# A change to a kernel

A Trainium2 kernel in Tile. Each change is traced through the code before it is run; then its result is given, and at the end why.

## The inputs

From the reference program:

~~~python
D_MODEL = 1024
BATCH = 1
SEQ = 512
DEPTH = 1
N_MIXERS = 4
CHUNK = 64
CONV_K = 5
PLE_DIM = 256
GDN_QK_HEADS = 8
GDN_V_HEADS = 16
GDN_HEAD_DIM = 128
GDN_KEY_WIDTH = GDN_QK_HEADS * GDN_HEAD_DIM
GDN_VAL_WIDTH = GDN_V_HEADS * GDN_HEAD_DIM
GDN_CONV_CH = 2 * GDN_KEY_WIDTH + GDN_VAL_WIDTH
GDN_IN = GDN_CONV_CH + GDN_VAL_WIDTH + 4 * GDN_V_HEADS
M2_D_INNER = 2 * D_MODEL
M2_HEAD_DIM = 64
M2_HEADS = M2_D_INNER // M2_HEAD_DIM
M2_GROUPS = 4
M2_HEADS_PER_GROUP = M2_HEADS // M2_GROUPS
M2_STATE = 128
M2_CONV_CH = M2_D_INNER + 2 * M2_GROUPS * M2_STATE
M2_IN = M2_D_INNER + M2_CONV_CH + 2 * M2_HEADS
HG_EXPAND = 128
HG_HEADS = D_MODEL // HG_EXPAND
HG_WIDTH = HG_HEADS * HG_EXPAND
HG_IN = 5 * HG_WIDTH
GLA_HEADS = 4
GLA_KEY_WIDTH = D_MODEL // 2
GLA_VAL_WIDTH = D_MODEL
GLA_K = GLA_KEY_WIDTH // GLA_HEADS
GLA_V = GLA_VAL_WIDTH // GLA_HEADS
GLA_GATE_RANK = 16
GLA_GATE_TEMP = 16.0
GLA_IN = 2 * GLA_KEY_WIDTH + 2 * GLA_VAL_WIDTH + 2 * GLA_GATE_RANK
~~~

The reference program's inputs, by name, type and shape:

~~~text
x: float32 [1, 512, 1024]
p: float32 [1, 1, 512, 256]
gdn_w_in: float32 [1, 1024, 6208]
gdn_conv_w: float32 [1, 5, 4096]
gdn_a_log: float32 [1, 2, 16]
gdn_dt_bias: float32 [1, 2, 16]
gdn_norm_w: float32 [1, 128]
gdn_w_out: float32 [1, 2048, 1024]
m2_w_in: float32 [0, 1024, 5184]
m2_conv_w: float32 [0, 5, 3072]
m2_conv_b: float32 [0, 3072]
m2_a_log: float32 [0, 2, 32]
m2_dt_bias: float32 [0, 2, 32]
m2_d: float32 [0, 32]
m2_norm_w: float32 [0, 2048]
m2_w_out: float32 [0, 2048, 1024]
hg_w_in: float32 [0, 1024, 5120]
hg_lb_logits: float32 [1, 1024]
hg_norm_w: float32 [0, 128]
hg_w_out: float32 [0, 1024, 1024]
gla_w_in: float32 [0, 1024, 3104]
gla_w_gk: float32 [0, 2, 16, 512]
gla_b_gk: float32 [0, 2, 512]
gla_norm_w: float32 [0, 256]
gla_w_out: float32 [0, 1024, 1024]
ln_g: float32 [1, 2, 1024]
ln_b: float32 [1, 2, 1024]
moe_w_group: float32 [1, 1024, 4]
moe_b_group: float32 [1, 4]
moe_w_router: float32 [1, 1024, 32]
moe_b_router: float32 [1, 32]
moe_w_gate: float32 [1, 4, 8, 1024, 256]
moe_w_up: float32 [1, 4, 8, 1024, 256]
moe_w_down: float32 [1, 4, 8, 256, 1024]
pe_w_gate: float32 [1, 1024, 1024]
pe_w_proj: float32 [1, 256, 1024]
~~~

## The kernel

This version passes the check below. Parts that the changes do not touch are left out, as marked.

~~~python
from contextlib import ExitStack
import concourse.bass as bass
import concourse.tile as tile
from concourse import mybir
from concourse._compat import with_exitstack
F32 = mybir.dt.float32
F32R = mybir.dt.float32r
BF16 = mybir.dt.bfloat16
I32 = mybir.dt.int32
AF = mybir.ActivationFunctionType
OP = mybir.AluOpType
AX = mybir.AxisListType
PSUM = bass.MemoryType.PSUM
P = 128
S = 512
D = 1024
KT = 8
NC_ = 4
NH = 16
NP = 8
ALPHA = 2.0 ** 0.25
EPS = 1e-6
LN_EPS = 1e-5
NEG = -1.0e30
NZ = (6, 5, 5, 0)
OVQ = 3
RA = 8
RB = 4
WS = 3
KQ = 4
YB = 1
HSOLVE = 0
HBUILD = 0
HSTEP = 500
ORD = 2
GE = "V"
BKK = 2
BK = 6
BW = 3
BKQ = 2
BSOL = 1
@with_exitstack
def program(ctx: ExitStack, tc: tile.TileContext, a: dict, out: bass.AP, dbg=None):
    nc = tc.nc
    V, A, G, T = nc.vector, nc.scalar, nc.gpsimd, nc.tensor
    consts = ctx.enter_context(tc.tile_pool(name="consts", bufs=1, side="left"))
    psum = ctx.enter_context(tc.tile_pool(name="psum", bufs=2, space=PSUM))
    def PT(shape, tag):
        return psum.tile(shape, F32, name=tag, bufs=1 if tag in ("pmisc", "ps3") else 2)
    ENG = mybir.EngineType
    tl, tr = ExitStack(), ExitStack()
    cst = consts.tile([P, 6, P], F32, name="cst")
    nc.sync.dma_start(cst, a["cst"])
    ident, UI, US, LI, LS, ones = (cst[:, i, :] for i in range(6))
    c1 = tl.enter_context(tc.tile_pool(name="c1", bufs=1, side="left"))
    cvw = c1.tile([P, 32, 5], F32, name="cvw")
    nc.sync.dma_start(cvw, a["conv_w"])
    gdnv = c1.tile([P, 2, 32], F32, name="gdnv")
    nc.sync.dma_start(gdnv[:, 0], a["a_log"].to_broadcast([P, 32]))
    nc.sync.dma_start(gdnv[:, 1], a["dt_bias"].to_broadcast([P, 32]))
    nw = c1.tile([P, 1], F32, name="nw")
    nc.sync.dma_start(nw, a["norm_w"])
    negm = c1.tile([P, 2, P], F32, name="negm")
    V.tensor_scalar(negm[:, 0], LS, NEG, None, op0=OP.mult)
    V.tensor_scalar(negm[:, 1], US, NEG, None, op0=OP.mult)
    big = tl.enter_context(tc.tile_pool(name="big", bufs=1, side="left"))
    wp = tl.enter_context(tc.tile_pool(name="wp", bufs=4, side="left"))
    hd = tr.enter_context(tc.tile_pool(name="hd", bufs=4, side="right"))
    wk = tr.enter_context(tc.tile_pool(name="wk", bufs=2, side="right"))
    dramp = ctx.enter_context(tc.tile_pool(name="dramp", bufs=1, space=bass.MemoryType.DRAM))
    ab_pool = tl.enter_context(tc.tile_pool(name="ab_pool", bufs=2, side="left"))
    sol = tl.enter_context(tc.tile_pool(name="sol", bufs=1, side="left"))
    xr2 = [ab_pool.tile([P, 4, S], F32, name="E") for _ in range(2)]
    xh = big.tile([P, KT, S], F32R, name="xh")
    xl = big.tile([P, KT, S], F32R, name="xl")
    wab = wp.tile([P, KT, 64], F32, name="wr", bufs=2)
    nc.sync.dma_start(wab, a["w_ab"])
    pab = psum.tile([P, NC_, 64], F32, name="pmisc", bufs=1)
    for kt in range(KT):
# ... lines 80 to 86 left out
    sm = tr.enter_context(tc.tile_pool(name="sm", bufs=1, side="right"))
    def sq(n, shape=(P, NC_, 32)):
        return sm.tile(list(shape), F32, name=n)
# ... lines 90 to 93 left out
    V.tensor_scalar(beta, beta, 1.0, None, op0=OP.add)
    V.reciprocal(beta, beta)
    tmp4 = wk.tile([P, 4, NC_, 32], F32, name="zs")
    e1, u1, d1, m1 = (tmp4[:, i] for i in range(4))
    A.activation(e1, ax, AF.Abs)
    A.activation(e1, e1, AF.Exp, scale=-1.0)
    V.tensor_scalar(u1, e1, 1.0, None, op0=OP.add)
# ... lines 101 to 103 left out
    V.tensor_scalar(m1, d1, 0.0, None, op0=OP.is_equal)
# ... lines 105 to 109 left out
    V.tensor_scalar(ax, ax, 0.0, None, op0=OP.max)
# ... lines 111 to 118 left out
    pg = psum.tile([P, 3, NC_, 32], F32, name="pmisc", bufs=1)
# ... lines 120 to 128 left out
    ptg = psum.tile([32, NC_, P], F32, name="pmisc", bufs=1)
    for c in range(NC_):
        T.transpose(ptg[:, c], gc[:, c], ident)
    gcT = wk.tile([32, NC_, P], F32, name="zs")
    V.tensor_copy(gcT, ptg)
    gcd = dramp.tile([32, NC_, P], F32, name="gcd")
# ... lines 135 to 139 left out
    def diag(f):
        for d in range(2):
            for b in range(4):
                q = 2 * d + b // 2
                f(d, b % 2, slice(32 * b, 32 * b + 32), slice(32 * q, 32 * q + 32))
    gcj = sm.tile([P, 16, NC_, 2], F32, name="gcj")
    diag(lambda d, w, s, q: V.tensor_copy(gcj[q, :, :, w], gc[s, :, 16 * d:16 * d + 16].rearrange("p c h -> p h c")))
    negb = sm.tile([P, 1, 32], F32, name="negb")
# ... lines 148 to 156 left out
    COPY = dict(G=G.tensor_copy, V=V.tensor_copy, A=lambda o, i: A.activation(o, i, AF.Copy))
    mark = {}
    def after(ins, gate):
        if gate is not None:
            tc.add_manual_dep(ins.ins, gate.ins.name, mybir.DependencyInfo(
                mybir.DependencyClass.NoSync, mybir.DependencyReason.DATA), reason="order")
    def project(src, parts, gate=None):
        ps = psum.tile([P, S], F32, name="pin")
        nk_ = len(parts)
        for k0 in range(0, nk_, 4):
            wr = wp.tile([P, 4, P], F32, name="wr", bufs=2)
            nc.sync.dma_start(wr, src[:, k0:k0 + 4])
            wh = wp.tile([P, 4, P], F32R, name="wh", bufs=BW)
            A.activation(wh, wr, AF.Copy)
            wl = wp.tile([P, 4, P], F32R, name="wl", bufs=BW)
# ... lines 172 to 182 left out
    def inproj(m, gate=None):
        return project(a["w_in"][m], xparts, gate)
    def conv_silu(ps, m, dst):
        y = wk.tile([P, S], F32, name="cv")
        A.activation(y, ps, AF.Copy, scale=cvw[:, m, 2:3])
        for j, (lo, hi) in ((0, (2, 512)), (1, (1, 512)), (3, (0, 511)), (4, (0, 510))):
            V.scalar_tensor_tensor(y[:, lo:hi], ps[:, lo + j - 2:hi + j - 2], cvw[:, m, j:j + 1],
                                   y[:, lo:hi], op0=OP.mult, op1=OP.add)
        A.activation(dst, y, AF.Silu)
    kcm, qcm, ktm, nv, kk, kq = {}, {}, {}, {}, {}, {}
    def do_k(p, gate=None):
        ps = inproj(8 + p, gate)
        kcm[p] = hd.tile([P, S], F32, name="kcm", bufs=BK)
        conv_silu(ps, 8 + p, kcm[p])
        pt = psum.tile([P, NC_, P], F32, name="pmisc", bufs=1)
        for c in range(NC_):
            T.transpose(pt[:, c], kcm[p][:, c * P:(c + 1) * P], ident)
        ktm[p] = hd.tile([P, NC_, P], F32, name="ktm", bufs=BK)
        A.activation(ktm[p], pt, AF.Copy)
        scr = wk.tile([P, P], F32, name="scr")
        for c in range(NC_):
            A.activation(scr, ktm[p][:, c], AF.Square, accum_out=nk2[:, c, p:p + 1])
        pk = psum.tile([P, NC_, P], F32, name="pmisc", bufs=1)
# ... lines 206 to 208 left out
        kk[p] = hd.tile([P, NC_, P], F32, name="kk", bufs=BKK)
        A.activation(kk[p], pk, AF.Copy)
    def do_q(p, gate=None):
        ps = inproj(p, gate)
        qcm[p] = hd.tile([P, S], F32, name="qcm", bufs=BK)
        conv_silu(ps, p, qcm[p])
        pt = psum.tile([P, NC_, P], F32, name="pmisc", bufs=1)
        for c in range(NC_):
            T.transpose(pt[:, c], qcm[p][:, c * P:(c + 1) * P], ident)
        scr = wk.tile([P, P], F32, name="scr")
        for c in range(NC_):
            A.activation(scr, pt[:, c], AF.Square, accum_out=nq2[:, c, p:p + 1])
        pk = psum.tile([P, NC_, P], F32, name="pmisc", bufs=1)
# ... lines 222 to 224 left out
        kq[p] = hd.tile([P, NC_, P], F32, name="kq", bufs=BKQ)
        A.activation(kq[p], pk, AF.Copy)
    def do_v(h, gate=None):
        ps = inproj(16 + h, gate)
        vc = wk.tile([P, S], F32, name="vc", bufs=1)
        conv_silu(ps, 16 + h, vc)
        pt = psum.tile([P, NC_, P], F32, name="pmisc", bufs=1)
        for c in range(NC_):
            T.transpose(pt[:, c], vc[:, c * P:(c + 1) * P], ident)
        if h % 2 == 0:
            nv[h // 2] = hd.tile([P, NC_, 2, P], F32, name="nv", bufs=3)
        V.tensor_tensor(nv[h // 2][:, :, h % 2], pt,
                        nk[:, :, h // 2:h // 2 + 1].to_broadcast([P, NC_, P]), op=OP.mult)
    def norms(qt):
        ps = slice(2 * qt, 2 * qt + 2)
        V.tensor_scalar(nk2[:, :, ps], nk2[:, :, ps], EPS, None, op0=OP.add)
        V.reciprocal(rk2[:, :, ps], nk2[:, :, ps])
        A.activation(nk[:, :, ps], nk2[:, :, ps], AF.Sqrt)
        for d in range(2):
            for e in range(2):
                hs = slice(16 * d + 4 * qt + e, 16 * d + 4 * qt + 4, 2)
                V.tensor_mul(sc[:, :, hs], beta[:, :, hs], rk2[:, :, ps])
                V.tensor_mul(scd[:, :, hs], sc[:, :, hs], egr[:, :, hs])
    def pre(qt):
        Nc = sol.tile([P, 32, 32], F32, name="N")
        for q in range(4):
            u0, t0 = 16 * (q // 2) + 4 * qt, 64 * (q % 2)
            nc.sync.dma_start(Nc[32 * q:32 * q + 32].rearrange("p (h c w) i -> p h c (w i)", h=4, c=4),
                              gcd[u0:u0 + 4, :, t0:t0 + 64][None].to_broadcast([32, 4, NC_, 64]))
        G.tensor_tensor(Nc, Nc, gcj[:, 4 * qt:4 * qt + 4].rearrange("p h c w -> p (h c w)")[:, :, None]
                        .to_broadcast([P, 32, 32]), op=OP.subtract)
        G.tensor_tensor(Nc, Nc, negb.to_broadcast([P, 32, 32]), op=OP.add)
        A.activation(Nc, Nc, AF.Exp)
        return Nc
    def solve(qt, Nc):
        kkc = sol.tile([P, 2, NC_, 2, 32], F32, name="kkc")
        nsc = sol.tile([P, 4, NC_, 2], F32, name="nsc")
        def gather(d, w, s, q):
            for pl in range(2):
                COPY[GE[(2 * d + w + pl) % len(GE)]](kkc[q, pl, :, w], kk[2 * qt + pl][s, :, s])
            V.tensor_scalar(nsc[q, :, :, w], sc[s, :, 16 * d + 4 * qt:16 * d + 4 * qt + 4]
                            .rearrange("p c h -> p h c"), -1.0, None, op0=OP.mult)
# ... lines 267 to 273 left out
        X = sol.tile([P, 32, 32], F32, name="YT")
        tmp = sol.tile([P, 16 * 16], F32, name="tmp")
# ... lines 276 to 286 left out
    def lay(qt, X):
        Ec = sol.tile([P, 32, 32], F32, name="Ec")
        Tc = sol.tile([P, 32, 32], F32, name="N")
# ... lines 290 to 295 left out
        T32 = sol.tile([P, NC_, 4, 32], F32, name="T32")
        T64 = sol.tile([P, NC_, 4, 64], F32, name="T64")
        def back(d, w, s, q):
            b = s.start // 32
            src = Tc[q].rearrange("p (h c w) i -> p w c h i", h=4, c=4)[:, w]
            if b % 2 == d:
                V.tensor_copy(T32[s], src)
            if b // 2 == d:
                o = 32 * w
                V.tensor_copy(T64[s, :, :, o:o + 32], src)
                if w == d:
                    G.memset(T64[s, :, :, 32 - o:64 - o], 0.0)
        diag(back)
        return Ec, T32, T64
    def build(qt, hf, Ec, T32, T64):
        E = ab_pool.tile([P, 16, P], F32, name="E")
        AT = ab_pool.tile([P, 16, P], F32, name="AT")
        c0 = (2 * hf, 2 - 2 * hf)
        for d in range(2):
            u0 = 16 * d + 4 * qt
            for cc in range(2):
                c = c0[d] + cc
                dc = wk.tile([P, 4, P], F32, name="dc", bufs=3)
# ... lines 319 to 331 left out
        def back(d, w, s, q):
            src = Ec[q].rearrange("p (h c w) i -> p w c h i", h=4, c=4)[:, w, c0[d]:c0[d] + 2]
            A.activation(E[s, 8 * d:8 * d + 8, s].rearrange("p (c h) i -> p c h i", c=2), src, AF.Copy)
        diag(back)
        def blocks(d, b):
            f, s = (2 * b, 2 * b + 1) if d == 0 else (2 * b + 1, 2 * b)
            return slice(32 * f, 32 * f + 32), slice(32 * s, 32 * s + 32)
        pq = psum.tile([P, 16, 32], F32, name="ps1")
        Q = wk.tile([P, 16, 32], F32, name="Q")
# ... lines 341 to 351 left out
        pe = psum.tile([P, 16, 32], F32, name="ps2")
        pt = psum.tile([P, 16, 32], F32, name="ps1")
# ... lines 354 to 370 left out
        pq = psum.tile([P, 8, 64], F32, name="ps1")
        Q = wk.tile([P, 8, 64], F32, name="Q")
# ... lines 373 to 376 left out
        A.activation(Q, pq, AF.Copy, scale=-1.0)
        pe = psum.tile([P, 8, 64], F32, name="ps2")
# ... lines 379 to 386 left out
    def steps(qt, hf, E, AT):
        if hf == 0:
            for pl in range(2):
                oacc[2 * qt + pl] = hd.tile([P, NC_, 2, P], F32, name="oacc", bufs=2)
        for n in (2 * hf, 2 * hf + 1):
            last = n == NC_ - 1
            for pl in range(2):
                for d in range(2):
# ... lines 395 to 401 left out
                    if n:
                        p1 = psum.tile([P, 2, 2, P], F32, name="ps1")
                        T.matmul(p1[:, 0], kcm[p][:, cs], st[p, d], start=True, stop=True, skip_group_check=True)
                        T.matmul(p1[:, 1], qcm[p][:, cs], st[p, d], start=True, stop=True, skip_group_check=True)
                        r = wk.tile([P, 2, P], F32, name="r", bufs=3)
# ... lines 407 to 417 left out
                    p2 = psum.tile([P, 2, P], F32, name="ps2")
                    for e in range(2):
                        T.matmul(p2[:, e], E[:, us + e], r[:, e], start=True, stop=True, skip_group_check=True)
                    w = wk.tile([P, 2, P], F32, name="w", bufs=3)
                    wd = wk.tile([P, 2, P], F32, name="wd", bufs=3)
# ... lines 423 to 426 left out
                    if not last:
                        p4 = psum.tile([P, 2, P], F32, name="ps2")
                        T.matmul(p4, ktm[p][:, c], wd, start=True, stop=True)
                        s2 = wk.tile([P, 2, P], F32, name="st", bufs=6)
# ... lines 431 to 437 left out
                    p3 = psum.tile([P, 2, P], F32, name="ps3", bufs=1)
# ... lines 439 to 445 left out
    z_dram = [ozd.tile([P, S], F32, name=f"zd{h}") for h in range(NH)]
    oz_dram = [ozd.tile([P, S], F32, name=f"ozd{h}") for h in range(NH)]
    def finish(p, sink=None):
        oa = oacc[p]
        ms = wk.tile([P, NC_, 2], F32, name="ms")
        scr = wk.tile([P, P], F32, name="scr")
# ... lines 452 to 454 left out
        rq2 = wk.tile([P, NC_, 1], F32, name="rq2")
        V.tensor_scalar(rq2[:, :, 0], nq2[:, :, p], EPS, 1.0 * P, op0=OP.add, op1=OP.mult)
        V.reciprocal(rq2, rq2)
        f = wk.tile([P, NC_, 2], F32, name="ff")
        V.scalar_tensor_tensor(f, ms, 1.0 / P, rq2.to_broadcast([P, NC_, 2]), op0=OP.mult, op1=OP.mult)
        V.tensor_scalar(f, f, EPS, None, op0=OP.add)
        V.reciprocal(f, f)
        V.tensor_tensor(f, f, rq2.to_broadcast([P, NC_, 2]), op=OP.mult)
        A.activation(f, f, AF.Sqrt)
        G.tensor_tensor(oa, oa, f[:, :, :, None].to_broadcast([P, NC_, 2, P]), op=OP.mult)
        for e in range(2):
            h = 2 * p + e
            pt = psum.tile([P, NC_, P], F32, name="pmisc", bufs=1)
            for c in range(NC_):
                T.transpose(pt[:, c], oa[:, c, e], ident)
            zs = wk.tile([P, S], F32, name="zs")
# ... lines 471 to 478 left out
    def do_z(h, gate=None):
        ps = inproj(32 + h, gate)
        zs = wk.tile([P, S], F32, name="zs")
        A.activation(zs, ps, AF.Silu)
        nc.sync.dma_start(z_dram[h], zs)
    def products(qt, gate=None):
        for p in (2 * qt, 2 * qt + 1):
            do_k(p, gate)
            do_q(p, gate)
        norms(qt)
    def hp(f, off, *args):
        if not off:
            return f(*args)
        with tc.high_priority(off):
            return f(*args)
    xacc_d = dramp.tile([P, NC_, D], F32, name="xacc")
    zt = list(range(NH))
    def do_z4(qt):
        nonlocal zt
        for h in zt[:NZ[qt]]:
            do_z(h)
        zt = zt[NZ[qt]:]
    def prod(qt):
        N = pre(qt)
        products(qt)
        X[qt] = solve(qt, N)
    X = {}
# ... lines 506 to 519 left out
    for qt in range(4):
# ... lines 521 to 542 left out
        if qt == 3:
            oh8 = big.tile([P, KT, S], F32R, name="xh")
            ol8 = big.tile([P, KT, S], F32R, name="xl")
            ov = [(oh8[:, h], ol8[:, h]) for h in range(8)]
            for n in ("kcm", "qcm", "ktm"):
                ov.append(tuple(hd.tile([P, S], F32R, name=n, bufs=BK) for _ in range(2)))
            o2 = hd.tile([P, 2, S], F32R, name="nv", bufs=3)
            ov.append((o2[:, 0], o2[:, 1]))
            for h, (oh, ol) in enumerate(ov):
                o = wk.tile([P, S], F32, name="zs")
# ... lines 553 to 555 left out
            for m in range(8):
                ps = project(a["w_out"][m], ov)
                yc = wk.tile([P, S], F32, name="cv")
                A.activation(yc, ps, AF.Copy)
                pt = psum.tile([P, NC_, P], F32, name="pin")
                for c in range(NC_):
                    T.transpose(pt[:, c], yc[:, c * P:(c + 1) * P], ident)
                xm = wk.tile([P, NC_, P], F32, name="zs")
# ... lines 564 to 567 left out
    per = ctx.enter_context(tc.tile_pool(name="per", bufs=1, side="left", reuse_waits="tile"))
    e1 = ExitStack()
    p1 = e1.enter_context(tc.tile_pool(name="p1", bufs=1, side="left", reuse_waits="tile"))
    x1h = per.tile([P, NC_, D], F32R, name="x1h")
    x1l = per.tile([P, NC_, D], F32R, name="x1l")
    ROW = per.tile([P, 528], F32, name="ROW")
    nc.sync.dma_start(ROW, a["rows"].to_broadcast([P, 528]))
    DESC, Q1, IO256, IO512 = ROW[:, 0:8], ROW[:, 8:16], ROW[:, 16:272], ROW[:, 16:528]
    VAL = per.tile([P, 8, 3], F32, name="VAL")
    nc.sync.dma_start(VAL, a["val"])
    x1 = per.tile([P, NC_, D], F32, name="x1")
    last_in = [nc.sync.dma_start(x1, xacc_d)]
    oh4 = p1.tile([P, 4, S], F32R, name="oh4")
    ol4 = p1.tile([P, 4, S], F32R, name="ol4")
    woh = p1.tile([P, 4, D], F32R, name="woh")
    wol = p1.tile([P, 4, D], F32R, name="wol")
    for h in range(4):
        for n in range(2):
            ns = slice(512 * n, 512 * n + 512)
            wr = p1.tile([P, 512], F32, name="wor", bufs=2)
# ... lines 588 to 594 left out
    ringA = rA.enter_context(tc.tile_pool(name="ringA", bufs=RA, side="right", reuse_waits="tile"))
    rts = ExitStack()
    rt = rts.enter_context(tc.tile_pool(name="rt", bufs=1, side="right", reuse_waits="tile"))
    x1d = dramp.tile([S, D], F32, name="x1d")
    def layernorm(dst, src, gb, pool):
        bs = pool.tile([P, 2, 6], F32, name="bs", bufs=2)
        for j in range(2):
            V.bn_stats(bs[:, j], src[:, j * 512:(j + 1) * 512])
        mv = pool.tile([P, 2], F32, name="mv", bufs=2)
        V.bn_aggr(mv, bs)
        x, y, t = (pool.tile([P, 1], F32, name=n, bufs=2) for n in ("lx", "ly", "lt"))
        V.tensor_scalar(x, mv[:, 1:2], LN_EPS, None, op0=OP.add)
        V.tensor_scalar(t.bitcast(I32), x.bitcast(I32), 1, None, op0=OP.arith_shift_right)
# ... lines 608 to 615 left out
    rx = rxs.enter_context(tc.tile_pool(name="rx", bufs=1, side="right", reuse_waits="tile"))
    lng = rx.tile([P, 2, D], F32, name="lng")
    last_in.append(nc.sync.dma_start(lng, a["ln"][:, 0:2].to_broadcast([P, 2, D])))
    wr = rx.tile([P, KT, 36], F32, name="wr")
    nc.sync.dma_start(wr, a["w_rt"])
    br = rt.tile([P, 1, 36], F32, name="br")
    nc.sync.dma_start(br, a["b_rt"].to_broadcast([P, 1, 36]))
    plg = PT([P, NC_, 36], "ps2")
    for i, c in enumerate((1, 2, 0, 3)):
# ... lines 625 to 633 left out
        xT = rx.tile([P, KT, P], F32, name="xT", bufs=2)
# ... lines 635 to 640 left out
        for kt in range(KT):
# ... lines 642 to 651 left out
    def rtile(shape, name, dt=F32, pool=None):
        return (pool or rt).tile([P] + list(shape), dt, name=name)
    lg = rtile((NC_, 36), "lg")
    V.tensor_tensor(lg, plg, br.to_broadcast([P, NC_, 36]), op=OP.add)
# ... lines 656 to 658 left out
    def first_max(src, n, nm):
        mx = rtile((NC_, 1), "mx" + nm)
        V.tensor_reduce(mx[:, :, 0], src, axis=AX.X, op=OP.max)
        oh = rtile((NC_, n), "oh" + nm)
        V.tensor_tensor(oh, src, mx.to_broadcast([P, NC_, n]), op=OP.is_equal)
        V.tensor_tensor(oh, oh, DESC[:, None, 8 - n:8].to_broadcast([P, NC_, n]), op=OP.mult)
        km = rtile((NC_, 1), "km" + nm)
        V.tensor_reduce(km[:, :, 0], oh, axis=AX.X, op=OP.max)
        V.tensor_tensor(oh, oh, km.to_broadcast([P, NC_, n]), op=OP.is_equal)
        return mx, oh
# ... lines 669 to 672 left out
    V.tensor_reduce(el, et, axis=AX.X, op=OP.add)
    m1, oh1 = first_max(el, 8, "1")
    V.scalar_tensor_tensor(el, oh1, -3.0e38, el, op0=OP.mult, op1=OP.add)
    m2, oh2 = first_max(el, 8, "2")
    OH = rtile((2, NC_, 32), "OH")
# ... lines 678 to 697 left out
    V.tensor_scalar(ci, ci, 5, None, op0=OP.arith_shift_right)
# ... lines 699 to 703 left out
    def of_token(tab, nm, tmp):
        r = rtile((2, NC_), nm)
        V.tensor_tensor(tmp, OH, tab[:, None].to_broadcast([P, 2, NC_, 32]), op=OP.mult)
        V.tensor_reduce(r, tmp, axis=AX.X, op=OP.add)
        return r
# ... lines 709 to 731 left out
    V.scalar_tensor_tensor(sel, b_, 3.0, tpre, op0=OP.add, op1=OP.add)
    dsel = rtile((2, NC_), "dsel")
    V.tensor_sub(dsel, tg, sel)
    V.scalar_tensor_tensor(dsel, b_, 0.0, dsel, op0=OP.is_equal, op1=OP.mult)
    V.tensor_add(sel, sel, dsel)
    main = rtile((2, NC_), "main")
    V.tensor_scalar(main, sel, 8.0, None, op0=OP.is_lt)
    sl = rtile((2, NC_), "sl")
    V.scalar_tensor_tensor(sl, sel, 32.0, u_, op0=OP.mult, op1=OP.add)
    gid = rtile((2, NC_), "gid")
    V.scalar_tensor_tensor(gid, tq, 256.0, sl, op0=OP.mult, op1=OP.add)
    V.scalar_tensor_tensor(gid, gid, 1.0, main, op0=OP.add, op1=OP.mult)
    sq_ = per.tile([P, 8, 8], F32, name="sq_")
# ... lines 745 to 751 left out
    V.tensor_reduce(jr, jf, axis=AX.X, op=OP.add)
    jsel = per.tile([P, 8, 4], I32, name="jsel")
# ... lines 754 to 756 left out
    V.tensor_tensor(ge, gl, gm.to_broadcast([P, NC_, 4]), op=OP.subtract)
    e2 = rtile((NC_, 1), "e2")
# ... lines 759 to 764 left out
    V.scalar_tensor_tensor(den, e2, 1.0, gp, op0=OP.add, op1=OP.mult)
    V.reciprocal(cw[:, 0], den[:, :, 0])
    V.tensor_mul(cw[:, 1], cw[:, 0], e2[:, :, 0])
    def quad_weights():
        c8 = rtile((2, 8, 8), "c8")
        V.tensor_scalar(c8[:, 0], sq_, 0.0, None, op0=OP.is_ge)
        V.scalar_tensor_tensor(c8[:, 0], sq_, 256.0, c8[:, 0], op0=OP.is_lt, op1=OP.mult)
        V.tensor_tensor(c8[:, 1], c8[:, 0], cw.rearrange("p k c -> p (k c)")[:, None, :].to_broadcast([P, 8, 8]),
                        op=OP.mult)
        V.tensor_add(cq, c8[:, 1, :, 0:4], c8[:, 1, :, 4:8])
    cq = per.tile([P, 8, NC_], F32, name="cq")
    def table(hot, cols, nm):
# ... lines 777 to 784 left out
        gf = per.tile([P, 16], F32, name="gf" + nm)
        V.scalar_tensor_tensor(gf, pln[:, 1], 128.0, pln[:, 0], op0=OP.mult, op1=OP.add)
        gi = per.tile([P, 16], I32, name="gi" + nm)
# ... lines 788 to 790 left out
        V.scalar_tensor_tensor(gf, yf, 1.0e5, gf, op0=OP.mult, op1=OP.add)
# ... lines 792 to 795 left out
    def flat(t):
        return t.rearrange("p k c -> p (k c)")
    def table_main():
        sec = rtile((2, NC_), "sec")
        V.tensor_scalar(sec, sel, 4.0, None, op0=OP.is_ge)
        s128 = rtile((2, NC_), "s128")
        V.scalar_tensor_tensor(s128, sec, -128.0, sl, op0=OP.mult, op1=OP.add)
        col = rtile((2, NC_), "col")
        V.scalar_tensor_tensor(col, tq, 2.0, sec, op0=OP.mult, op1=OP.add)
        V.scalar_tensor_tensor(col, col, 1.0, main, op0=OP.add, op1=OP.mult)
        V.tensor_scalar(col, col, -1.0, None, op0=OP.add)
        hot = rtile((8, P), "hot", BF16)
        V.tensor_tensor(hot, IO256[:, None, 0:P].to_broadcast([P, 8, P]),
                        flat(s128)[:, :, None].to_broadcast([P, 8, P]), op=OP.is_equal)
        cols = rtile((8, 16), "cols")
        V.tensor_tensor(cols, IO32[:, None, 0:16].to_broadcast([P, 8, 16]),
                        flat(col)[:, :, None].to_broadcast([P, 8, 16]), op=OP.is_equal)
        return table(hot, cols, "m")
    NL = 16
    def table_over():
        lim = rtile((1, 32), "lim")
        V.tensor_scalar(lim, pre, -32.0, 160.0, op0=OP.mult, op1=OP.add)
        V.tensor_scalar(lim, lim, 32.0, None, op0=OP.max)
        nb = rtile((1, 32), "nb")
        V.tensor_sub(nb, cnt, lim)
        nbi = rtile((1, 32), "nbi", I32)
        V.tensor_scalar(nbi, nb, 0.0, 127.0, op0=OP.max, op1=OP.add)
        V.tensor_scalar(nbi, nbi, 7, None, op0=OP.arith_shift_right)
        V.tensor_copy(nb, nbi)
        cum = rtile((2, 1, 32), "cum")
        V.tensor_copy(cum[:, 0], nb)
        for j in range(5):
            s_, d_ = cum[:, j % 2], cum[:, 1 - j % 2]
            o = 1 << j
            V.tensor_copy(d_[:, :, :o], s_[:, :, :o])
            V.tensor_add(d_[:, :, o:], s_[:, :, o:], s_[:, :, :32 - o])
        inc = cum[:, 1]
        exc = rtile((1, 32), "exc")
        V.tensor_sub(exc, inc, nb)
        ntot = per.tile([P, 1], I32, name="ntot")
        V.tensor_copy(ntot, inc[:, 0, 31:32])
        le = ek.tile([P, NL, 32], BF16, name="h")
        V.tensor_tensor(le, IO32[:, :NL, None].to_broadcast([P, NL, 32]), exc.to_broadcast([P, NL, 32]), op=OP.is_ge)
        l2 = ek.tile([P, NL, 32], BF16, name="h")
        V.tensor_tensor(l2, IO32[:, :NL, None].to_broadcast([P, NL, 32]), inc.to_broadcast([P, NL, 32]), op=OP.is_lt)
        V.tensor_mul(le, le, l2)
        V.tensor_tensor(le, le, IO32[:, None, :].to_broadcast([P, NL, 32]), op=OP.mult)
        ef = rtile((NL,), "ef")
        V.tensor_reduce(ef, le, axis=AX.X, op=OP.add)
        ei = rtile((NL,), "ei", I32)
        V.tensor_copy(ei, ef)
        elist = per.tile([P, 2, NL], I32, name="elist")
        V.tensor_scalar(elist[:, 0], ei, 7, None, op0=OP.bitwise_and)
        V.tensor_scalar(elist[:, 1], ei, 3, None, op0=OP.arith_shift_right)
        tlim = of_token(lim.to_broadcast([P, NC_, 32]), "tlim", t32)
        texc = of_token(exc.to_broadcast([P, NC_, 32]), "texc", t32b)
        V.tensor_sub(tlim, rank, tlim)
        oi = rtile((2, 2, NC_), "oi", I32)
        V.tensor_copy(oi[:, 0], tlim)
        V.tensor_scalar(oi[:, 1], oi[:, 0], 127, None, op0=OP.bitwise_and)
        V.tensor_scalar(oi[:, 0], oi[:, 0], 7, None, op0=OP.arith_shift_right)
        of = rtile((2, 2, NC_), "of")
        V.tensor_copy(of, oi)
        V.tensor_add(texc, texc, of[:, 0])
        V.scalar_tensor_tensor(texc, main, -1000.0, texc, op0=OP.mult, op1=OP.add)
        hot = rtile((8, P), "hot", BF16)
        V.tensor_tensor(hot, IO256[:, None, 0:P].to_broadcast([P, 8, P]),
                        flat(of[:, 1])[:, :, None].to_broadcast([P, 8, P]), op=OP.is_equal)
        cols = rtile((8, 16), "cols")
        V.tensor_tensor(cols, IO32[:, None, 0:16].to_broadcast([P, 8, 16]),
                        flat(texc)[:, :, None].to_broadcast([P, 8, 16]), op=OP.is_equal)
        return ntot, elist, table(hot, cols, "o")
    pj_d = dramp.tile([P, NC_, D], F32, name="pjd")
    with tc.tile_pool(name="pjp", bufs=1, side="left", reuse_waits="tile") as pjp:
        pT = pjp.tile([P, 2, S], F32, name="pT")
        nc.sync.dma_start(pT, a["pT"])
        wpj = pjp.tile([P, 2, D], F32, name="wpj")
        nc.sync.dma_start(wpj, a["pe_p"])
        for c in range(NC_):
            pj = pjp.tile([P, D], F32, name="pj", bufs=2)
            for n in range(2):
                ps = PT([P, 512], "pin")
                for f in range(2):
                    T.matmul(ps, pT[:, f, c * P:(c + 1) * P], wpj[:, f, 512 * n:512 * n + 512],
# ... lines 880 to 882 left out
    z = x1
    t2 = ExitStack()
    ringB = t2.enter_context(tc.tile_pool(name="ringB", bufs=RB, side="left", reuse_waits="tile"))
    ek = t2.enter_context(tc.tile_pool(name="ek", bufs=2, side="left", reuse_waits="tile"))
    ROLE = (ENG.DVE, ENG.DVE, ENG.DVE, ENG.Activation)
    def one_hot(q):
        At = ek.tile([P, NC_, 256], F32R, name="At", bufs=1)
        for c in range(NC_):
            a0 = ek.tile([P, 256], F32, name="h")
            V.tensor_scalar(a0, IO256, sq_[:, q, c:c + 1], None, op0=OP.is_equal)
            V.scalar_tensor_tensor(At[:, c], IO256, sq_[:, q, 4 + c:5 + c], a0, op0=OP.is_equal, op1=OP.add)
        return At
    def select(At):
        xgT = ek.tile([P, KT, 256], F32, name="xgT")
        for k2 in range(4):
            pt = PT([P, 2, 256], "pmisc")
            for i in range(2):
                ks = slice((2 * k2 + i) * P, (2 * k2 + i + 1) * P)
                for c in range(NC_):
                    for n, x_ in enumerate((x1h, x1l)):
                        T.matmul(pt[:, i], x_[:, c, ks], At[:, c], start=(i == 0 and c == 0 and n == 0),
                                 stop=(c == NC_ - 1 and n == 1), skip_group_check=True)
            A.activation(xgT[:, 2 * k2:2 * k2 + 2], pt, AF.Copy)
        return xgT
    def fetch(q, xg):
        for t in range(2):
            nc.gpsimd.indirect_dma_start(out=xg[:, t], out_offset=None, in_=x1d[:, :],
                                         in_offset=bass.IndirectOffsetOnAxis(ap=gim[:, 2 * q + t:2 * q + t + 1], axis=0))
    def fetched(xg):
        xgT = ek.tile([P, KT, 256], F32, name="xgT")
        for k2 in range(4):
            pt = PT([P, 2, 256], "pmisc")
            for i in range(2):
                for t in range(2):
                    T.transpose(pt[:, i, t * P:(t + 1) * P], xg[:, t, (2 * k2 + i) * P:(2 * k2 + i + 1) * P], ident)
            A.activation(xgT[:, 2 * k2:2 * k2 + 2], pt, AF.Copy)
        return xgT
    def stage(w, js):
        ws = ek.tile([P, 4, 512], F32, name="ws", bufs=WS)
        for p in range(4):
            src = w[:, bass.ds(js[p], 1)]
            if ROLE[p] == ENG.DVE:
                V.tensor_copy(ws[:, p:p + 1], src)
            else:
                A.activation(ws[:, p:p + 1], src, AF.Copy)
        return ws
    def quad(ps, l, w, first, last):
        for j in range(4):
            T.matmul(ps[32 * j:32 * j + 32], l[:, 32 * j:32 * j + 32], w[:, j], start=first, stop=last,
                     skip_group_check=True)
    def quad_js(q):
        return [nc.values_load(jsel[0:1, q, p:p + 1], engines=[ROLE[p]], min_val=0, max_val=3) for p in range(4)]
    def act(pg):
        h = ek.tile([P, 256], F32, name="h")
        A.activation(h, pg[:, 0:256], AF.Silu)
        V.tensor_mul(h, h, pg[:, 256:512])
        return h
    def flip_h(h):
        pt = PT([P, 2, P], "pmisc")
        for f in range(2):
            T.transpose(pt[:, f], h[:, f * P:(f + 1) * P], ident)
        hT = ek.tile([P, 2, P], F32, name="hT", bufs=4)
        V.tensor_copy(hT, pt)
        return hT
    def load_gu(q, kt):
        w = ringA.tile([P, 4, 512], F32, name="w")
        i = nc.sync.dma_start(w, a["w_gu"][q, kt])
        if q == 0 and kt == 0:
            for j in last_in:
                after(i, j)
        return w
    def load_dn(q, n, f):
        w = ringB.tile([P, 4, 512], F32, name="w")
        nc.sync.dma_start(w, a["w_dn"][q, f, n])
        return w
    def up(q, xgT, js):
        pg = [PT([P, 512], "ps1" if q % 2 else "pin") for _ in range(2)]
        for kt in range(KT):
            quad(pg[0], xgT[:, kt, 0:P], gu[kt], kt == 0, kt == KT - 1)
            quad(pg[1], xgT[:, kt, P:2 * P], stage(gu[kt], js), kt == 0, kt == KT - 1)
            if q < 7:
                gu[kt] = load_gu(q + 1, kt)
        return pg
    def slots(q):
        oh = e2.tile([P, 2, 512], F32R, name="oh", bufs=1)
        for t in range(2):
            V.tensor_scalar(oh[:, t], IO512, gfm[:, 2 * q + t:2 * q + t + 1], None, op0=OP.is_equal)
        return oh
    def down(q, hT, js):
        ys = []
        for n in range(2):
            py = [PT([P, 512], "ps2") for _ in range(2)]
            for f in range(2):
                w = dn[n, f]
                quad(py[0], hT[0][:, f], w, f == 0, f == 1)
                quad(py[1], hT[1][:, f], stage(w, js), f == 0, f == 1)
                if q < 7:
                    dn[n, f] = load_dn(q + 1, n, f)
            y = (ek.tile([P, 2, 2, 512], F32R, name="xgT") if q > 5 and n else
                 e2.tile([P, 2, 2, 512], F32R, name="y", bufs=YB))
            for t in range(2):
                A.activation(y[:, t, 0], py[t], AF.Copy)
                V.tensor_tensor(y[:, t, 1], py[t], y[:, t, 0].bitcast(F32), op=OP.subtract)
            ys.append(y)
        return ys
    def combine(oh, y, c, tag):
        pc = PT([P, 512], tag)
        for t in range(2):
            for i in range(2):
                T.matmul(pc, oh[:, t, c * P:(c + 1) * P], y[:, t, i], start=(t + i == 0), stop=(t + i == 2))
        return pc
    def add(q, c, n, pc):
        ns = slice(512 * n, 512 * n + 512)
        V.scalar_tensor_tensor(z[:, c, ns], pc, cq[:, q, c:c + 1], z[:, c, ns], op0=OP.mult, op1=OP.add)
    def overflow():
        nv_ = nc.values_load(ntot[0:1, 0:1], min_val=0, max_val=NL)
        with tc.For_i(0, nv_, 1) as i:
            q = nc.values_load(elist[0:1, 0, bass.ds(i, 1)], min_val=0, max_val=7)
            j = nc.values_load(elist[0:1, 1, bass.ds(i, 1)], min_val=0, max_val=3)
            ii = per.tile([P, 1], I32, name="ii")
            V.tensor_copy(ii, gio[:, bass.ds(i, 1)])
            ff = per.tile([P, 2], F32, name="ff")
            V.tensor_copy(ff[:, 0:1], gfo[:, bass.ds(i, 1)])
            V.tensor_scalar(ff[:, 1:2], ff[:, 0:1], -512.0, None, op0=OP.add)
            xy = e2.tile([P, 2, D], F32, name="y", bufs=YB)
            xg, y = xy[:, 0], xy[:, 1]
            nc.gpsimd.indirect_dma_start(out=xg, out_offset=None, in_=x1d[:, :],
                                         in_offset=bass.IndirectOffsetOnAxis(ap=ii, axis=0))
            xt = ek.tile([P, 4, 512], F32, name="ws", bufs=WS)
            for n in range(2):
                pt = PT([P, 4, P], "pmisc")
                for k in range(4):
                    T.transpose(pt[:, k], xg[:, (4 * n + k) * P:(4 * n + k + 1) * P], ident)
                A.activation(xt[:, n].rearrange("p (k t) -> p k t", k=4), pt, AF.Copy)
            pg = PT([P, 512], "ps2")
            for k4 in range(2):
                w = ek.tile([P, 4, 512], F32, name="ws", bufs=WS)
                for k in range(4):
                    kt = 4 * k4 + k
                    nc.sync.dma_start(w[:, k:k + 1], a["w_gu"][bass.ds(q, 1), kt, :, bass.ds(j, 1)]
                                      .rearrange("o p j f -> (o p) j f"))
                    T.matmul(pg, xt[:, k4, k * P:(k + 1) * P], w[:, k], start=(kt == 0), stop=(kt == KT - 1))
            hT = flip_h(act(pg))
            w = ek.tile([P, 4, 512], F32, name="ws", bufs=WS)
            for n in range(2):
                py = PT([P, 512], "ps2")
                for f in range(2):
                    k = 2 * n + f
                    nc.sync.dma_start(w[:, k:k + 1], a["w_dn"][bass.ds(q, 1), f, n, :, bass.ds(j, 1)]
                                      .rearrange("o p j f -> (o p) j f"))
                    T.matmul(py, hT[:, f], w[:, k], start=(f == 0), stop=(f == 1))
                (A.copy if n else V.tensor_copy)(y[:, 512 * n:512 * n + 512], py)
            oh = e2.tile([P, 2, 512], F32, name="oh", bufs=1)
            for k in range(2):
                V.tensor_scalar(oh[:, k], IO512, ff[:, k:k + 1], None, op0=OP.is_equal)
            for c in range(NC_):
                for n in range(2):
                    ns = slice(512 * n, 512 * n + 512)
                    for k in range(2):
                        pc = PT([P, 512], "ps2")
                        T.matmul(pc, oh[:, k, c * P:(c + 1) * P], y[:, ns], start=True, stop=True)
                        V.scalar_tensor_tensor(z[:, c, ns], pc, cw[:, k, c:c + 1], z[:, c, ns], op0=OP.mult,
                                               op1=OP.add)
    NF = [(n, f) for n in range(2) for f in range(2)]
    gu = [load_gu(0, kt) for kt in range(KT)]
    dn = {nf: load_dn(0, *nf) for nf in NF}
    xgT = select(one_hot(0))
    gim, gfm = table_main()
    quad_weights()
    for q in range(6):
        js = quad_js(q)
        if q:
            oh = slots(q)
        pg = up(q, xgT, js)
        if q + 1 < KQ:
            xgT = select(one_hot(q + 1))
        else:
            if q + 1 == KQ:
                m1 = per.tile([P, NC_, D], F32, name="x1h")
                m2 = per.tile([P, NC_, D], F32, name="x1l")
                fetch(q + 1, m1[:, 0:2])
                fetch(q + 2, m1[:, 2:4])
                xp = 0
            xgT = fetched(m1[:, 2 * xp:2 * xp + 2])
            if q + 3 < 8:
                fetch(q + 3, m1[:, 2 * xp:2 * xp + 2])
            xp = 1 - xp
        if q == 0:
            ntot, elist, (gio, gfo) = table_over()
            rts.close()
            e2 = t2.enter_context(tc.tile_pool(name="e2", bufs=1, side="left", reuse_waits="tile"))
            oh = slots(0)
        hT = [flip_h(act(p)) for p in pg]
        for n, y in enumerate(down(q, hT, js)):
            for c in range(NC_):
                add(q, c, n, combine(oh, y, c, "ps1" if q % 2 else "pin"))
        if q == OVQ:
            overflow()
    js6, js7 = quad_js(6), quad_js(7)
    man = tc.manual_schedule(engines={ENG.PE, ENG.DVE, ENG.Activation, ENG.Pool, ENG.SP})
    man.__enter__()
    oh = slots(6)
    pg = up(6, xgT, js6)
    h = [act(p) for p in pg]
    xgT = fetched(m1[:, 2 * xp:2 * xp + 2])
    hT = [flip_h(x) for x in h]
    ys = down(6, hT, js6)
    lng2, wgr = m2[:, 0:2], [m2[:, 2], m2[:, 3]] + [m1[:, 2 * (1 - xp) + i] for i in range(2)]
    nc.sync.dma_start(lng2, a["ln"][:, 2:4].to_broadcast([P, 2, D]))
    for n, y in enumerate(ys):
        for c in range(NC_):
            add(6, c, n, combine(oh, y, c, "pin"))
    oh = slots(7)
    pg = up(7, xgT, js7)
    h = [act(p) for p in pg]
    hT = [flip_h(x) for x in h]
    wh_, wl_ = ([ringA.tile([P, 2, D], F32R, name="w") for _ in range(4)] for _ in range(2))
    wgh, wgl = ([w[:, i] for w in ws for i in range(2)] for ws in (wh_, wl_))
    def load_wg(kt):
        nc.sync.dma_start(wgr[kt % 4], a["pe_g"][kt])
    def split_wg(kt, e=None):
        A.activation(wgh[kt], wgr[kt % 4], AF.Copy)
        if e:
            e.tensor_tensor(wgl[kt], wgr[kt % 4], wgh[kt].bitcast(F32), op=OP.subtract)
    def split_v(kt):
        V.tensor_tensor(wgl[kt], wgr[kt % 4], wgh[kt].bitcast(F32), op=OP.subtract)
    def flip(c):
        r = []
        for n in range(2):
            pt = PT([P, 4, P], "ps3" if n else "pmisc")
            for k in range(4):
                T.transpose(pt[:, k], z[:, c, (4 * n + k) * P:(4 * n + k + 1) * P], ident)
            r.append(pt)
        return r
    def flip_split(c, r):
        for n in range(2):
            ks = slice(4 * n, 4 * n + 4)
            A.activation(xs[c % 2][:, 0, ks], r[n], AF.Copy)
            V.tensor_tensor(xs[c % 2][:, 1, ks], r[n], xs[c % 2][:, 0, ks].bitcast(F32), op=OP.subtract)
    def gate_mm(c, pg, n, kt):
        h, l = xs[c % 2][:, 0], xs[c % 2][:, 1]
        for m, (x_, w_) in enumerate(((h, wgh), (h, wgl), (l, wgh))):
            T.matmul(pg[n], x_[:, kt], w_[kt][:, 512 * n:512 * n + 512], start=(kt == 0 and m == 0),
                     stop=(kt == KT - 1 and m == 2))
    def gate_out(c, n, pg, e):
        ns = slice(512 * n, 512 * n + 512)
        sg = sgs[:, (2 * c + n) % 4]
        A.activation(sg, pg[n], AF.Sigmoid)
        e.tensor_tensor(sg, sg, pj[c // 2][:, c % 2, ns], op=OP.mult)
        e.tensor_tensor(z[:, c, ns], z[:, c, ns], sg, op=OP.add)
        nc.sync.dma_start(out[c * P:(c + 1) * P, ns], z[:, c, ns])
    for kt in range(4):
        load_wg(kt)
    ys = down(7, hT, js7)
    xs = [ringB.tile([P, 2, KT, P], F32R, name="w") for _ in range(2)]
    pj = [ringB.tile([P, 2, D], F32, name="w") for _ in range(2)]
    sgs = ek.tile([P, 4, 512], F32, name="ws", bufs=WS)
    pc = [combine(oh, ys[n], 0, "pin") for n in range(2)]
    split_wg(0, G)
    split_wg(1, G)
# ... lines 1143 to 1145 left out
    split_wg(3, G)
    layernorm(z[:, 0], z[:, 0], lng2, per)
    split_v(2)
    for kt in range(4, KT):
        load_wg(kt)
    for i in range(2):
        nc.sync.dma_start(pj[i], pj_d[:, 2 * i:2 * i + 2])
    pc = [combine(oh, ys[n], 1, "pin") for n in range(2)]
    r = flip(0)
    flip_split(0, r)
# ... lines 1156 to 1162 left out
        pg = [PT([P, 512], "ps2" if c % 2 else "ps1") for _ in range(2)]
        order = [(n, kt) for n in range(2) for kt in range(KT)] if c else [(n, kt) for kt in range(KT) for n in range(2)]
        for i, (n, kt) in enumerate(order):
# ... lines 1166 to 1222 left out
def kernel(**inputs):
# ... lines 1224 to 1228 left out
    aps = {k[3:]: nc.dram_tensor(k, v.shape, mybir.dt.from_np(v.dtype), kind="ExternalInput").ap()
           for k, v in arrays.items()}
    out = nc.dram_tensor("out_0", (S, D), F32, kind="ExternalOutput").ap()
# ... lines 1232 to 1236 left out
~~~

## The check

Each version is built for the chip and then run in the instruction-level simulator with its race detector on. The run must end, and the outputs must be finite and agree with the reference within bounds. A version can fail by a data race, a semaphore race, a deadlock, NaN or inf, wrong values, a read of memory that it has not written, or a refusal by the build. The simulator fills memory that was never written with NaN and refuses most reads of bytes that still belong to an earlier tile. Tile gives a tile its slot at its first write; tiles of one tag take their slots in the order in which the code first writes them, while other ready work may be reordered; a deadlock over slots is found when the kernel is built. The race detector takes semaphore waits and drains, with what follows from them, as order. Queue order serves between TensorE's matmuls and transposes, except in the row-tile case below; on another engine it does not order a compute instruction's write after an earlier compute instruction's read, whatever the distance. It also counts as data races, when nothing orders them, two engines on one PSUM bank and 32-partition quadrant, reads included; two matmuls from different row tiles of one tiling mode into one bank and quadrant; and two Pool instructions in which different Q7 cores both read or both write the same 16 partitions, the cores being counted from each operand's start partition. A wait on an engine's compute instruction covers its earlier compute instructions. Most reads of SBUF or PSUM bytes last written under another tensor's name are refused, padding included.

## Change 1, to the kernel above

~~~diff
--- before.py
+++ after.py
@@ -892,31 +892,30 @@
             V.tensor_scalar(a0, IO256, sq_[:, q, c:c + 1], None, op0=OP.is_equal)
             V.scalar_tensor_tensor(At[:, c], IO256, sq_[:, q, 4 + c:5 + c], a0, op0=OP.is_equal, op1=OP.add)
         return At
+    def gather(f):
+        xgT = ek.tile([P, KT, 256], F32, name="xgT")
+        def part(k2):
+            pt = PT([P, 2, 256], "ps3" if k2 % 2 else "pmisc")
+            for i in range(2):
+                f(pt[:, i], 2 * k2 + i, i == 0)
+            A.activation(xgT[:, 2 * k2:2 * k2 + 2], pt, AF.Copy)
+        return xgT, [lambda k2=k2: part(k2) for k2 in range(4)]
     def select(At):
-        xgT = ek.tile([P, KT, 256], F32, name="xgT")
-        for k2 in range(4):
-            pt = PT([P, 2, 256], "pmisc")
-            for i in range(2):
-                ks = slice((2 * k2 + i) * P, (2 * k2 + i + 1) * P)
-                for c in range(NC_):
-                    for n, x_ in enumerate((x1h, x1l)):
-                        T.matmul(pt[:, i], x_[:, c, ks], At[:, c], start=(i == 0 and c == 0 and n == 0),
-                                 stop=(c == NC_ - 1 and n == 1), skip_group_check=True)
-            A.activation(xgT[:, 2 * k2:2 * k2 + 2], pt, AF.Copy)
-        return xgT
+        def f(pt, k, first):
+            for c in range(NC_):
+                for n, x_ in enumerate((x1h, x1l)):
+                    T.matmul(pt, x_[:, c, k * P:(k + 1) * P], At[:, c], start=(first and c == 0 and n == 0),
+                             stop=(c == NC_ - 1 and n == 1), skip_group_check=True)
+        return gather(f)
     def fetch(q, xg):
         for t in range(2):
             nc.gpsimd.indirect_dma_start(out=xg[:, t], out_offset=None, in_=x1d[:, :],
                                          in_offset=bass.IndirectOffsetOnAxis(ap=gim[:, 2 * q + t:2 * q + t + 1], axis=0))
     def fetched(xg):
-        xgT = ek.tile([P, KT, 256], F32, name="xgT")
-        for k2 in range(4):
-            pt = PT([P, 2, 256], "pmisc")
-            for i in range(2):
-                for t in range(2):
-                    T.transpose(pt[:, i, t * P:(t + 1) * P], xg[:, t, (2 * k2 + i) * P:(2 * k2 + i + 1) * P], ident)
-            A.activation(xgT[:, 2 * k2:2 * k2 + 2], pt, AF.Copy)
-        return xgT
+        def f(pt, k, first):
+            for t in range(2):
+                T.transpose(pt[:, t * P:(t + 1) * P], xg[:, t, k * P:(k + 1) * P], ident)
+        return gather(f)
     def stage(w, js):
         ws = ek.tile([P, 4, 512], F32, name="ws", bufs=WS)
         for p in range(4):
@@ -942,7 +941,7 @@
         for f in range(2):
             T.transpose(pt[:, f], h[:, f * P:(f + 1) * P], ident)
         hT = ek.tile([P, 2, P], F32, name="hT", bufs=4)
-        V.tensor_copy(hT, pt)
+        A.activation(hT, pt, AF.Copy)
         return hT
     def load_gu(q, kt):
         w = ringA.tile([P, 4, 512], F32, name="w")
@@ -955,35 +954,46 @@
         w = ringB.tile([P, 4, 512], F32, name="w")
         nc.sync.dma_start(w, a["w_dn"][q, f, n])
         return w
-    def up(q, xgT, js):
+    def up(q, xgT, js, fill):
         pg = [PT([P, 512], "ps1" if q % 2 else "pin") for _ in range(2)]
+        ws = stage(gu[0], js)
         for kt in range(KT):
-            quad(pg[0], xgT[:, kt, 0:P], gu[kt], kt == 0, kt == KT - 1)
-            quad(pg[1], xgT[:, kt, P:2 * P], stage(gu[kt], js), kt == 0, kt == KT - 1)
+            w, s_ = gu[kt], ws
+            if kt < KT - 1:
+                ws = stage(gu[kt + 1], js)
+            quad(pg[0], xgT[:, kt, 0:P], w, kt == 0, kt == KT - 1)
+            quad(pg[1], xgT[:, kt, P:2 * P], s_, kt == 0, kt == KT - 1)
             if q < 7:
                 gu[kt] = load_gu(q + 1, kt)
+            if fill:
+                fill.pop(0)()
         return pg
     def slots(q):
         oh = e2.tile([P, 2, 512], F32R, name="oh", bufs=1)
         for t in range(2):
             V.tensor_scalar(oh[:, t], IO512, gfm[:, 2 * q + t:2 * q + t + 1], None, op0=OP.is_equal)
         return oh
-    def down(q, hT, js):
+    def down(q, hT, js, fill):
         ys = []
+        ws = stage(dn[0, 0], js)
         for n in range(2):
             py = [PT([P, 512], "ps2") for _ in range(2)]
             for f in range(2):
-                w = dn[n, f]
+                w, s_ = dn[n, f], ws
+                if n + f < 2:
+                    ws = stage(dn[NF[2 * n + f + 1]], js)
                 quad(py[0], hT[0][:, f], w, f == 0, f == 1)
-                quad(py[1], hT[1][:, f], stage(w, js), f == 0, f == 1)
+                quad(py[1], hT[1][:, f], s_, f == 0, f == 1)
                 if q < 7:
                     dn[n, f] = load_dn(q + 1, n, f)
-            y = (ek.tile([P, 2, 2, 512], F32R, name="xgT") if q > 5 and n else
-                 e2.tile([P, 2, 2, 512], F32R, name="y", bufs=YB))
+            y = (ek.tile([P, 2, 2, 512], F32R, name="xgT") if n else
+                 e2.tile([P, 2, 2, 512], F32R, name="y", bufs=1))
             for t in range(2):
                 A.activation(y[:, t, 0], py[t], AF.Copy)
                 V.tensor_tensor(y[:, t, 1], py[t], y[:, t, 0].bitcast(F32), op=OP.subtract)
             ys.append(y)
+            if fill:
+                fill.pop(0)()
         return ys
     def combine(oh, y, c, tag):
         pc = PT([P, 512], tag)
@@ -1046,56 +1056,54 @@
     NF = [(n, f) for n in range(2) for f in range(2)]
     gu = [load_gu(0, kt) for kt in range(KT)]
     dn = {nf: load_dn(0, *nf) for nf in NF}
-    xgT = select(one_hot(0))
+    xgT, parts = select(one_hot(0))
+    for f in parts:
+        f()
     gim, gfm = table_main()
     quad_weights()
-    for q in range(6):
-        js = quad_js(q)
-        if q:
-            oh = slots(q)
-        pg = up(q, xgT, js)
+    ntot, elist, (gio, gfo) = table_over()
+    rts.close()
+    e2 = t2.enter_context(tc.tile_pool(name="e2", bufs=1, side="left", reuse_waits="tile"))
+    jss = [quad_js(q) for q in range(8)]
+    xp, fill = 0, []
+    for q in range(8):
+        if q == 0 or q == OVQ + 1:
+            man = tc.manual_schedule(engines={ENG.PE, ENG.DVE, ENG.Activation, ENG.Pool, ENG.SP})
+            man.__enter__()
+        js = jss[q]
+        if q < 7 and q + 1 < KQ:
+            At = one_hot(q + 1)
+        pg = up(q, xgT, js, fill)
+        h = [act(p) for p in pg]
+        parts = []
         if q + 1 < KQ:
-            xgT = select(one_hot(q + 1))
-        else:
+            xgT, parts = select(At)
+        elif q < 7:
             if q + 1 == KQ:
                 m1 = per.tile([P, NC_, D], F32, name="x1h")
                 m2 = per.tile([P, NC_, D], F32, name="x1l")
                 fetch(q + 1, m1[:, 0:2])
                 fetch(q + 2, m1[:, 2:4])
-                xp = 0
-            xgT = fetched(m1[:, 2 * xp:2 * xp + 2])
+            xgT, parts = fetched(m1[:, 2 * xp:2 * xp + 2])
+        if parts:
+            parts.pop(0)()
+        hT = [flip_h(x) for x in h]
+        if parts:
+            parts.pop(0)()
+        oh = slots(q)
+        ys = down(q, hT, js, parts)
+        if KQ <= q + 1 < 8:
             if q + 3 < 8:
                 fetch(q + 3, m1[:, 2 * xp:2 * xp + 2])
             xp = 1 - xp
-        if q == 0:
-            ntot, elist, (gio, gfo) = table_over()
-            rts.close()
-            e2 = t2.enter_context(tc.tile_pool(name="e2", bufs=1, side="left", reuse_waits="tile"))
-            oh = slots(0)
-        hT = [flip_h(act(p)) for p in pg]
-        for n, y in enumerate(down(q, hT, js)):
-            for c in range(NC_):
-                add(q, c, n, combine(oh, y, c, "ps1" if q % 2 else "pin"))
+        fill = [lambda q=q, c=c, n=n, y=y, oh=oh: add(q, c, n, combine(oh, y, c, "ps1" if q % 2 else "pin"))
+                for n, y in enumerate(ys) for c in range(NC_)]
+        if q == 6:
+            lng2, wgr = m2[:, 0:2], [m2[:, 2], m2[:, 3]] + [m1[:, 2 * (1 - xp) + i] for i in range(2)]
+            nc.sync.dma_start(lng2, a["ln"][:, 2:4].to_broadcast([P, 2, D]))
         if q == OVQ:
+            man.__exit__(None, None, None)
             overflow()
-    js6, js7 = quad_js(6), quad_js(7)
-    man = tc.manual_schedule(engines={ENG.PE, ENG.DVE, ENG.Activation, ENG.Pool, ENG.SP})
-    man.__enter__()
-    oh = slots(6)
-    pg = up(6, xgT, js6)
-    h = [act(p) for p in pg]
-    xgT = fetched(m1[:, 2 * xp:2 * xp + 2])
-    hT = [flip_h(x) for x in h]
-    ys = down(6, hT, js6)
-    lng2, wgr = m2[:, 0:2], [m2[:, 2], m2[:, 3]] + [m1[:, 2 * (1 - xp) + i] for i in range(2)]
-    nc.sync.dma_start(lng2, a["ln"][:, 2:4].to_broadcast([P, 2, D]))
-    for n, y in enumerate(ys):
-        for c in range(NC_):
-            add(6, c, n, combine(oh, y, c, "pin"))
-    oh = slots(7)
-    pg = up(7, xgT, js7)
-    h = [act(p) for p in pg]
-    hT = [flip_h(x) for x in h]
     wh_, wl_ = ([ringA.tile([P, 2, D], F32R, name="w") for _ in range(4)] for _ in range(2))
     wgh, wgl = ([w[:, i] for w in ws for i in range(2)] for ws in (wh_, wl_))
     def load_wg(kt):
@@ -1133,7 +1141,6 @@
         nc.sync.dma_start(out[c * P:(c + 1) * P, ns], z[:, c, ns])
     for kt in range(4):
         load_wg(kt)
-    ys = down(7, hT, js7)
     xs = [ringB.tile([P, 2, KT, P], F32R, name="w") for _ in range(2)]
     pj = [ringB.tile([P, 2, D], F32, name="w") for _ in range(2)]
     sgs = ek.tile([P, 4, 512], F32, name="ws", bufs=WS)
~~~

### Trace

1. The diff, hunk by hunk.
 - `gather(f)`: replaces the loops in `select` and `fetched`. It allocates one `xgT` and returns four deferred `part` closures; the PSUM tag alternates `pmisc`/`ps3`.
 - `flip_h`: the evacuation moves from VectorE to ScalarE.
 - `up`: takes `fill`, stages one `ws` ahead, and pops one closure per `kt`.
 - `down`: stages ahead, pops one fill per `n`. Its `n=1` result now always uses the `ek` tag `xgT`, and `n=0` uses `e2` tag `y` with one buffer.
 - Main loop: `table_over`, `rts.close()` and `e2` move before the loop. All `quad_js` are loaded up front, and q runs 0..7 with manual scheduling around 0..3 and 4..7. The combines/adds of q become `fill`, run inside `up(q+1)`. `overflow()` is called after `fill` is built for q = 3.
 - Tail: `down(7)` is removed and `ys` comes from the loop.

2. `gather`. `pt` is [P,2,256] fp32 = 2048 bytes, one bank. `PT` gives `pmisc` and `ps3` one buffer each, and `pin`, `ps1`, `ps2` two each, so there are 1+1+2+2+2 = 8 banks, which fits. In `select`, `first` is true only for i = 0, so one start clears the bank and the i = 1 columns find their bits clear and overwrite. That matches the PSUM page of the Trainium skill, which lets later groups on disjoint columns rely on the first clear. The `k` index runs 2*k2+i = 0..7. Closed by `start=(first and c == 0 and n == 0)`.

3. Are all four parts run before `xgT` is read? For q = 0..6, `parts` has 4 entries: one popped after `act`, one after `flip_h`, and two inside `down` (n = 0 and 1). All precede `up(q+1)`. For q = 7, `parts` is empty and every pop is guarded. Closed.

4. `flip_h` on ScalarE: it reads PSUM and writes SBUF in fp32, which is legal for that engine. The `hT` shape [P,2,P] is unchanged. Closed.

5. Staging indices. In `up`, kt = 0 uses `stage(gu[0])` and stages gu[1]; kt = 6 stages gu[7]; kt = 7 stages nothing. `gu[kt] = load_gu(q+1, kt)` happens after `w` and `s_` were used. Two `ws` are live at most against `WS = 3`. In `down`, n+f < 2 holds for (0,0), (0,1), (1,0), and `NF[2n+f+1]` is (0,1), (1,0), (1,1). Correct.

6. Tag `xgT`, two slots. Order of first writes: xgT0, xgT1, y0(n=1), xgT2, y1(n=1), and so on. y0(n=1) needs xgT0, whose reads ended in `up(0)`. xgT2 needs xgT1, read in `up(1)`, which comes earlier in code than `select(At)` of q = 1. y1(n=1) needs y0(n=1), whose combines are popped in `up(1)`, earlier than `down(1)`. No cycle here.

7. Fill counts and banks. `fill` holds 2×4 = 8 closures and `up` has 8 trips, so all go. Combine of odd q uses `ps1` while `up(q+1)`, even, holds `pin`; the reverse holds for even q. No clash of live slots. `oh=oh`, `y=y` are bound as defaults, so late binding is no fault. `add` reads the global `cq`, written by `quad_weights` before the loop.

8. Tags `y` and `oh` in `e2`, one slot each, in ordinary trips. At q = 1, `up(1)` runs the fill of q = 0 (reads of oh0 and y0), then `slots(1)` writes oh1 and `down(1)` writes y1. Reads come first in code, so releases are reachable.

9. The same two tags at q = 3, where the order differs. After `down(3)`, `fill` is built but not run: its eight closures read `oh[:, t, ...]` (oh3) and `y[:, t, i]` (y3 with n = 0 in `e2`). Then come the lines
 `if q == OVQ:` / `man.__exit__(None, None, None)` / `overflow()`.
 Inside `overflow`: `xy = e2.tile([P, 2, D], F32, name="y", bufs=YB)` with `YB = 1`, and `oh = e2.tile([P, 2, 512], F32, name="oh", bufs=1)`. Both share tags with y3 and oh3.
 Question: is y3 released before `xy` is first written, by the `indirect_dma_start(out=xg, ...)`? y3's release depends on all its accessors. Those include the combines of `fill`, which are emitted in `up(4, xgT, js, fill)`, after `overflow()` in code and inside the second `manual_schedule`.

10. Can the combines move ahead of the overflow loop? The first write of `xy` sits in `tc.For_i(0, nv_, 1)`, whose body and loop edges come before the q = 4 code. The q = 4 code is in a manual schedule on PE, DVE, Activation, Pool and SP, entered after the loop. On PE, the combines follow quads of `up(4)` that read `ws` tiles, and those tiles take their slots behind the loop's own `ws` tiles. The loop's transposes need `xg`, which needs the `y` slot, which needs the combines. The adds also follow the overflow's writes of `z` as traced. So the loop waits on y3's release and y3's last readers wait on the loop: a cycle. `oh` forms a second one by the same route. In the earlier kernel, the adds of q = 3 stood before `overflow()`, so the slots were free.

11. Remaining places. `jss` loads 32 values, 24 on VectorE and 8 on ScalarE, half of them kept live through the overflow loop; the Trainium skill does not say how many registers there are, so a build refusal there stays possible but is not shown. `table_over` before the loop uses `ek` tag `h`, and its rtiles precede `rts.close()`. m1 takes the slot of x1h at q = 3, after `select` of At3 was emitted at q = 2: in order. `fetch(q+3)` follows the parts that read that half of m1. The end of the second manual schedule lies in lines left out.

12. Weighing. The slot cycle at q = OVQ is independent of data and of schedule, and is found while the kernel is being built, before any simulation could show a race or wrong values. The register count is the only rival and is unsupported. The forecast is a deadlock over the `y` and `oh` slots of `e2`.

Verdict before the run: it deadlocks (chance of passing: 4 in 100).

### Result

The version deadlocked.

~~~text
DeadlockException: Deadlock detected!
Tile w_9675 (needed by I-9676, InstDMACopy from kernel.py::948) is waiting for a slot of tag 'w' (without tag= or offset=, a tile's tag is its name) of pool 'ringA' (bufs=8); all of that tag's slots are held by w_9197, w_9218, w_9239, w_9260, w_9281, w_9302, w_9323, w_9339.
Tile y_9545 (needed by I-9500, BassTileLoopBlock from kernel.py::1009) is waiting for a slot of tag 'y' (without tag= or offset=, a tile's tag is its name) of pool 'e2' (bufs=1); all of that tag's slots are held by y_9430.
If the tiles on a line above must be live at the same time, raise bufs= for their tag or give some of them another tag.
  line 1239, in kernel: with tile.TileContext(nc, schedule_with_timeline_sim=True) as tc:
~~~

## Trying a fix

Step 9 found it, with step 10's cycle: the loop block I-9500 needs `y_9545`, while `y_9430` keeps the one `e2` slot for pending combines. The `ringA` line follows: `w_9675` waits in `load_gu` behind eight tiles whose last readers include `up(4)`'s quads. The pending `fill` must run before `overflow()`.

~~~diff
--- before.py
+++ after.py
@@ -1103,4 +1103,7 @@
             nc.sync.dma_start(lng2, a["ln"][:, 2:4].to_broadcast([P, 2, D]))
         if q == OVQ:
+            for f in fill:
+                f()
+            fill = []
             man.__exit__(None, None, None)
             overflow()
~~~

All eight combines and adds of q = 3 now precede the loop, so `y` and `oh` in `e2` are released before `xy` and the loop's `oh` are written. They use `ps1`, free after `act`, and `up(4)` accepts an empty `fill`. What remains is what the deadlock may have hidden: the 32 values in `jss`, half of them kept across the loop, could exhaust registers, and the left-out tail could hold another order fault. A pass is somewhat likelier than not. Chance of passing: 72 in 100.

The patched version passed the check.

The run confirms the order: the eight combines of q = 3 are emitted before `overflow()`, and the 32 values of `jss` and the left-out tail raised no fault in the check; the patched version was not run on a chip. The patch cures the slot cycle. It gives up the interleaving of these combines with `up(4)`; the closures of q = 0 to 2 and 4 to 6 keep theirs.

## Why change 1 failed

The rule that decides is one slot per tag, released only after its last reader, with the loop taken as one unit that needs the slot. The first part comes from `bufs=1` and `YB = 1` in the code, the second from the message. In the earlier kernel the `add(q, c, n, combine(...))` loop of q = 3 stood before `overflow()`, so its readers were never left behind the loop.

On a chip. The build stops while the instructions are being ordered, so no program exists and nothing reaches a chip.

The trace in hindsight. The forecast was right. Steps 9 and 10 decided it.

Step 7 is false in "so all go": that holds for q = 0 to 6, except that the patched version runs the closures of q = 3 before the loop. The eight closures built at q = 7 have no later `up` call in the printed lines, and the tail calls `combine` itself.

Step 10's second cycle through `oh` fits the code, but the message names `y` and not `oh`; the repair frees both slots.

Step 11's register doubt over 32 loaded values is settled: the patched version keeps `jss` and builds. Step 11 also left the end of the second manual schedule to omitted lines, without a guess.

To carry over. When a change defers the readers of a tile into closures, check that they can still run before the first write that needs the tile's slot. A loop block needs its slots as one unit, so check also the one trip where such a block is inserted.
